# Retention, mLSTM and S5 mixing block with a gated feed-forward

A Trainium2 kernel in Tile, and a series of changes to it. Each change is traced through the code, then its result is given.

Weight blocks are loaded on the sync queue into `wraw`; ScalarE copies each to an F32R high part and VectorE subtracts to get the low part, and `chunk(i)` runs these three stages a few items ahead of the matmuls. Activations are split the same way, so one `ps` holds the main sum in columns `:T` and the corrections in `T:`, which `fm_evac` adds. Mixer heads, norms and evacuations are Python generators that `pump` steps by modelled clocks (`clk`), and their order of stepping is the order in which instructions are written. The `room` counters keep PSUM tiles from being requested before earlier ones are evacuated. After the output projection the manual schedule is closed and the feed-forward runs under Tile's own scheduling.

## The inputs

The reference program's inputs, by name, type and shape:

~~~text
x: float32 [1, 256, 2048]
norm1_w: float32 [1, 2048]
w_in: float32 [1, 2048, 5900]
mlstm_conv_w: float32 [1, 4, 1536]
mlstm_conv_b: float32 [1, 1536]
mlstm_gate_b: float32 [1, 12]
ret_gn_w: float32 [1, 768]
mlstm_gn_w: float32 [1, 768]
s5_A_re: float32 [1, 32, 64]
s5_A_im: float32 [1, 32, 64]
s5_log_step: float32 [1, 32]
s5_B_re: float32 [1, 32, 64, 16]
s5_B_im: float32 [1, 32, 64, 16]
s5_C_re: float32 [1, 32, 16, 64]
s5_C_im: float32 [1, 32, 16, 64]
s5_D: float32 [1, 512]
s5_glu_w: float32 [1, 512, 512]
s5_glu_b: float32 [1, 512]
w_out: float32 [1, 2048, 2048]
norm2_w: float32 [1, 2048]
ffn_w_up: float32 [1, 2048, 11264]
ffn_conv_w: float32 [1, 3, 11264]
ffn_conv_b: float32 [1, 11264]
ffn_w_down: float32 [1, 5632, 2048]
final_norm_w: float32 [2048]
~~~

## The kernel

This version passes the check below. Parts that the changes do not touch are left out, as marked.

~~~python
import math
from contextlib import ExitStack
import numpy as np
import concourse.bass as bass
import concourse.tile as tile
from concourse import mybir
from concourse._compat import with_exitstack
F32 = mybir.dt.float32
F32R = mybir.dt.float32r
I32 = mybir.dt.int32
AF = mybir.ActivationFunctionType
ALU = mybir.AluOpType
T = 256
DM = 2048
KT = DM // 128
H6 = 6
DFF = 5632
NFF = DFF // 128
EPS = 1e-6
CH = 1024
_PP = {}
_n = 0
# ... lines 23 to 26 left out
NPP = _n
NP0 = _PP["n2"][0]
QK_ORDER = [0, 6, 1, 7, 2, 8, 3, 9, 4, 10, 5, 11]
@with_exitstack
def kernel_body(ctx: ExitStack, tc: tile.TileContext, a: dict, out: bass.AP):
    nc = tc.nc
    ADD, SUB, MUL, MAX = ALU.add, ALU.subtract, ALU.mult, ALU.max
    const = ctx.enter_context(tc.tile_pool(name="const", bufs=1))
    tiny = ctx.enter_context(tc.tile_pool(name="tiny", bufs=1))
    wraw = ctx.enter_context(tc.tile_pool(name="wraw", bufs=4))
    whi = ctx.enter_context(tc.tile_pool(name="whi", bufs=4))
    wlo = ctx.enter_context(tc.tile_pool(name="wlo", bufs=3))
    p2 = ctx.enter_context(tc.tile_pool(name="p2", bufs=47))
    p1 = ctx.enter_context(tc.tile_pool(name="p1", bufs=25))
    ps_a = ctx.enter_context(tc.tile_pool(name="ps_a", bufs=4, space=bass.MemoryType.PSUM))
    ps_m = ctx.enter_context(tc.tile_pool(name="ps_m", bufs=1, space=bass.MemoryType.PSUM))
    uid = [0]
    def name(p):
        uid[0] += 1
        return f"{p}_{uid[0]}"
    def s2(dt=F32):
        return p2.tile([128, 512], dt, tag="s2", name=name("s2"))
    def s1(dt=F32):
        return p1.tile([128, 256], dt, tag="s1", name=name("s1"))
    def acc_t():
        if not auto[0]:
            need("acc")
            room["acc"] -= 1
        return ps_a.tile([128, 512], F32, tag="acc", name=name("acc"))
    def mis_t():
        return ps_m.tile([128, 512], F32, tag="mis", bufs=2, name=name("mis"))
    def tn(shape, dt=F32):
        n = name("t")
        return tiny.tile(list(shape), dt, tag=n, name=n)
    def tp(shape, dt=F32):
        n = int(np.prod(shape[1:]))
        return tiny.tile(list(shape), dt, tag=f"tmp{n}", bufs=10, name=name("tp"))
# ... lines 64 to 66 left out
    def lat():
        return "dve", clk.dve + 0.13
    def finish(gen):
        while True:
            try:
                next(gen)
            except StopIteration as e:
                return e.value
    def free(ap):
        return int(np.prod(ap.shape[1:]))
# ... lines 77 to 96 left out
    class Act:
        @staticmethod
        def copy(o, i):
            clk.act += 0.1 + 0.00083 * free(o)
            return nc.scalar.copy(o, i)
        @staticmethod
        def activation(o, i, fn, **kw):
            clk.act += 0.19 + 0.00083 * free(o)
            return nc.scalar.activation(o, i, fn, **kw)
    V, S = Vec(), Act()
    def mm(o, lhsT, rhs, start, stop, par=1):
        fast = lhsT.dtype == F32R
        clk.pe += max(free(o) / 2400.0, 0.107) * (1 if fast else 4 if free(o) > 64 else 2) / par
        nc.tensor.matmul(o, lhsT=lhsT, rhs=rhs, start=start, stop=stop)
    def tr(o, i, ident):
        clk.pe += 0.11
        nc.tensor.transpose(o, i, ident)
    hi_tasks, lo_tasks = [], []
    room = {"mis": 2, "pair": 1, "half": 0, "acc": 4, "s4": 8}
    def take(key, n=1):
        return "obj", lambda: room[key] >= n
    def need(key, n=1):
        while room[key] < n:
            clk.pe += 0.25
            pump()
    def add(gen, hi=False):
        (hi_tasks if hi else lo_tasks).append([gen, ("dve", 0.0)])
    def step(lst, t):
        try:
            t[1] = next(t[0])
        except StopIteration:
            lst.remove(t)
    def pump(slack=None, until=None):
        lim = clk.pe + (SLACK if slack is None else slack) if until is None else until
        at_most = 0.5 if slack is None else slack
        while True:
            soon = None
            for lst in (hi_tasks, lo_tasks):
                for t in lst:
                    kind, at = t[1]
                    if kind == "obj":
                        ok = at()
                    elif kind == "pe":
                        ok = at <= clk.pe
                    elif kind == "act":
                        ok = at <= clk.dve and clk.act < clk.pe + at_most
                    else:
                        ok = at <= clk.dve
                        if not ok:
                            soon = at if soon is None else min(soon, at)
                    if ok and (lst is hi_tasks or clk.dve < lim):
                        step(lst, t)
                        break
                else:
                    continue
                break
            else:
                if soon is not None and soon <= lim:
                    clk.dve = soon
                    continue
                clk.dve = max(clk.dve, min(lim, clk.pe) - 1.0)
                return
    def drain():
        while hi_tasks or lo_tasks:
            n = len(hi_tasks) + len(lo_tasks)
            was = [t[1] for t in hi_tasks + lo_tasks]
            pump(1e9)
            if was == [t[1] for t in hi_tasks + lo_tasks]:
                clk.pe += 0.5
    pp0 = const.tile([128, NP0], F32, name="pp0")
    pp1 = const.tile([128, NPP - NP0], F32, name="pp1")
    ident = const.tile([128, 128], F32, name="ident")
    onesm = const.tile([128, 128], F32, name="onesm")
    def P(key, i=None, j=None):
        lo, hi = _PP[key]
        pp = pp0
        if lo >= NP0:
            pp, lo, hi = pp1, lo - NP0, hi - NP0
        if i is None:
            return pp[:, lo:hi]
        return pp[:, lo + i:lo + (i + 1 if j is None else j)]
    items = []
    def add_stream(ap, n, step=CH):
        first = len(items)
        for c in range(0, n, step):
            items.append((ap[:, c:min(c + step, n)], min(step, n - c)))
        return first
    items += [(a["wu"][:, 512 * i:512 * (i + 1)], 512) for i in range(2)]
    add_stream(a["wu"][:, CH:], KT * 512 - CH)
    st_fm = [None] * 4 + [add_stream(a["wfm"][f], KT * 128) for f in range(6)]
    st_tm = [add_stream(a["wtm0"], KT * 396, 2 * 396)]
    tm_cols = [396] + [384] * 7
    st_tm.append(add_stream(a["wtm"][0], KT * 384, 768))
    st_fm += [add_stream(a["wfm"][f], KT * 128) for f in range(6, 18)]
    st_tm += [add_stream(a["wtm"][i], KT * 384, 768) for i in range(1, 6)]
    st_tm.append(add_stream(a["wtm"][6], KT * 384, 768))
    LATE = 4
    PARTS = [[(0, 6), (6, 9)], [(9, 12)], [(12, 16)]]
    wo_first = {}
    for i, part in enumerate(PARTS):
        if i == len(PARTS) - 1:
            st_glu = add_stream(a["glu"], 4 * 512)
        for f in range(LATE):
            for k0, k1 in part:
                wo_first[f, k0] = add_stream(a["wout"][f][:, k0 * 128:k1 * 128], (k1 - k0) * 128)
    st_out = [None] * LATE + [add_stream(a["wout"][f], KT * 128) for f in range(LATE, 16)]
    st_up = [add_stream(a["wup"][f], KT * 128) for f in range(2 * NFF)]
    st_dn = [add_stream(a["wdn"][f], NFF * 128) for f in range(16)]
    raw, high, split, ready = {}, {}, {}, {}
    nxt = [0, 0, 0]
    LD, LH, LL = 5, 3, 2
    SLACK = 1.5
    HP = 300
    auto = [False]
    def loads_to(i):
        while nxt[0] <= min(i, len(items) - 1):
            j = nxt[0]
            ap, n = items[j]
            t = wraw.tile([128, CH], F32, tag="wr", name=f"wr{j}")
            nc.sync.dma_start(out=t[:, :n], in_=ap)
            clk.dma = max(clk.dma, clk.pe - 6.0) + n / 680.0
            raw[j] = t, clk.dma + 0.2
            nxt[0] += 1
    def highs_to(i):
        while nxt[1] <= min(i, len(items) - 1):
            j = nxt[1]
            loads_to(j)
            n = items[j][1]
            h = whi.tile([128, CH], F32R, tag="wh", name=f"wh{j}")
            clk.act = max(clk.act, raw[j][1])
            S.copy(h[:, :n], raw[j][0][:, :n])
            high[j] = (h, clk.act)
            nxt[1] += 1
    def lows_to(i):
        while nxt[2] <= min(i, len(items) - 1):
            j = nxt[2]
            highs_to(j)
            n = items[j][1]
            (t, _), (h, at) = raw.pop(j), high.pop(j)
            l = wlo.tile([128, CH], F32R, tag="wl", name=f"wl{j}")
            clk.dve = max(clk.dve, at + 0.1)
            V.tensor_tensor(l[:, :n], t[:, :n], h[:, :n], op=SUB)
            split[j] = (h, l)
            ready[j] = clk.dve + 0.1
            nxt[2] += 1
    def chunk(i, back=0):
        if auto[0]:
            with tc.high_priority(offset=HP):
                loads_to(i + LD)
                highs_to(i + LH)
                lows_to(i + LL)
        else:
            loads_to(i + LD)
            highs_to(i + LH - back)
            lows_to(i + LL - back)
        clk.pe = max(clk.pe, ready[i])
        return split.pop(i)
    def rsqrt_(q, shape):
# ... lines 255 to 273 left out
        return z
    def exp_(x, shape, lo=-87.0, hi=88.0):
        c = tp(shape)
        V.tensor_scalar(c, x, lo, hi, op0=MAX, op1=ALU.min)
        yield lat()
        n = tp(shape)
        V.tensor_scalar(n, c, 1.4426950408889634, 12582912.0, op0=MUL, op1=ADD)
        yield lat()
        V.tensor_scalar_add(n, n, -12582912.0)
        yield lat()
        f = tp(shape)
        V.scalar_tensor_tensor(f, n, -0.693145751953125, c, op0=MUL, op1=ADD)
        ni = tp(shape, I32)
        V.tensor_scalar(ni, n, 127.0, None, op0=ADD)
        yield lat()
        V.scalar_tensor_tensor(f, n, -1.42860682030941723e-6, f, op0=MUL, op1=ADD)
        V.tensor_scalar(ni, ni, 23, None, op0=ALU.logical_shift_left)
        yield lat()
        p = tp(shape)
        V.tensor_scalar(p, f, 1 / 5040, 1 / 720, op0=MUL, op1=ADD)
        yield lat()
        for k in (1 / 120, 1 / 24, 1 / 6, 0.5, 1.0, 1.0):
            V.tensor_tensor(p, p, f, op=MUL)
            yield lat()
            V.tensor_scalar_add(p, p, k)
            yield lat()
        r = tn(shape)
        V.tensor_tensor(r, p, ni.bitcast(F32), op=MUL)
        yield lat()
        return r
    sq_acc = {}
    def add_square(key, src):
        n = src.shape[-1]
        if key not in sq_acc:
            sq_acc[key] = s2() if n > T else s1()
            S.activation(sq_acc[key], src, AF.Square)
        else:
            sq = s2() if n > T else s1()
            S.activation(sq, src, AF.Square)
            V.tensor_tensor(sq_acc[key], sq_acc[key], sq, op=ADD)
    def norm_scale(key):
# ... lines 315 to 335 left out
        bc = const.tile([128, T], F32, tag="rbc", name=f"rbc{key}")
# ... lines 337 to 339 left out
    def split_scaled(dst, src, scale):
        S.activation(dst[:, :T], src, AF.Copy, scale=scale)
        V.scalar_tensor_tensor(dst[:, T:], src, scale, dst[:, :T], op0=MUL, op1=SUB)
    def fm_part(ps, hl, ks, k0, acts, nk):
        h, l = hl
        for k in ks:
            w = slice((k - k0) * 128, (k - k0 + 1) * 128)
            mm(ps, lhsT=h[:, w], rhs=acts[k], start=(k == 0), stop=False)
            mm(ps[:, T:], lhsT=l[:, w], rhs=acts[k][:, :T], start=False, stop=(k == nk - 1))
    def fm_tile(first, acts, nk=KT):
        ps = acc_t()
        per = CH // 128
        for c in range(0, nk, per):
            fm_part(ps, chunk(first + c // per), range(c, min(c + per, nk)), c, acts, nk)
            if not auto[0]:
                pump()
        return ps
    def fm_sum(ps):
        b = s1()
        S.copy(b, ps[:, T:])
        t = s1()
        V.tensor_tensor(t, ps[:, :T], b, op=ADD)
        return t
    def fm_evac(ps, kind="acc"):
        yield "dve", clk.pe + 0.1
        b = s1()
        clk.act = max(clk.act, clk.dve)
        S.copy(b, ps[:, T:])
        yield "dve", clk.act + 0.1
        t = s1()
        V.tensor_tensor(t, ps[:, :T], b, op=ADD)
        room[kind] += 1
        yield lat()
        return t
    def tm_tile(i, evac):
        first, n = st_tm[i], tm_cols[i]
        ps = [acc_t(), acc_t()]
        for k in range(KT):
            if k % 2 == 0:
                h, l = chunk(first + k // 2)
            w = slice((k % 2) * n, (k % 2 + 1) * n)
            for t in range(2):
                xh = xs[k][:, t * 128:(t + 1) * 128]
                xl = xs[k][:, T + t * 128:T + (t + 1) * 128]
                mm(ps[t][:, :n], lhsT=xh, rhs=h[:, w], start=(k == 0), stop=False)
                mm(ps[t][:, :n], lhsT=xh, rhs=l[:, w], start=False, stop=False)
                mm(ps[t][:, :n], lhsT=xl, rhs=h[:, w], start=False, stop=(k == KT - 1))
            if k % 2 == 1:
                pump()
        def task():
            yield "dve", clk.pe + 0.1
            clk.act = max(clk.act, clk.dve)
            for t in range(2):
                evac(t, ps[t])
                room["acc"] += 1
        add(task(), hi=True)
        pump()
    mix = {}
    st = {}
    def s5_params():
        sh = [128, 16]
        step_ = yield from exp_(P("ls"), sh)
        arg, th = tn(sh), tn(sh)
        V.tensor_tensor(arg, P("are"), step_, op=MUL)
        V.tensor_tensor(th, P("aim"), step_, op=MUL)
        c2 = math.floor((2.0 * math.pi - 6.28125) * 2.0 ** 20) / 2.0 ** 20
        c3 = 2.0 * math.pi - 6.28125 - c2
        def angle():
# ... lines 408 to 479 left out
        yield lat()
        V.tensor_tensor(fi, t3, t4, op=SUB)
        V.tensor_tensor(fr, fr, den, op=MUL)
        yield lat()
        V.tensor_tensor(fi, fi, den, op=MUL)
        yield lat()
        yield "obj", lambda: "late" in st
        braw, (cr, ci), ident, _ = st["late"]
        yield "dve", st["late"][3]
        frb = fr[:, :, None].to_broadcast([128, 16, 32])
        fib = fi[:, :, None].to_broadcast([128, 16, 32])
        br, bi = [b.rearrange("p (j c) -> p j c", j=16) for b in braw]
        o, tmp = [s2(), s2()], [s2(), s2()]
        v3 = "p (j c) -> p j c"
        for i, (b0, b1) in enumerate(((br, bi), (bi, br))):
            V.tensor_tensor(o[i].rearrange(v3, j=16), b0, frb, op=MUL)
            V.tensor_tensor(tmp[i].rearrange(v3, j=16), b1, fib, op=MUL)
            yield "dve", 0
        for i, op in enumerate((SUB, ADD)):
            V.tensor_tensor(o[i], o[i], tmp[i], op=op)
        yield "dve", 0
        ncr = s2()
        V.tensor_scalar(ncr, cr, -1.0, None, op0=MUL)
        V.tensor_scalar(ci, ci, -1.0, None, op0=MUL)
        yield "pe", clk.dve + 0.2
        bt = []
        for i in range(2):
            yield take("mis")
            ps = mis_t()
            for c in range(4):
                tr(ps[:, c * 128:(c + 1) * 128], o[i][:, c * 128:(c + 1) * 128], ident)
# ... lines 511 to 522 left out
        def square():
            V.tensor_tensor(tt, ei, ei, op=MUL)
            V.scalar_tensor_tensor(ei, ei, 2.0, er, op0=MUL, op1=MUL)
            yield lat()
            V.tensor_scalar(er, tt, -2.0, 1.0, op0=MUL, op1=ADD)
            yield lat()
        def double(cv, sv, js, n, m):
            erb = er[:, js][:, :, None].to_broadcast([128, n, m])
            eib = ei[:, js][:, :, None].to_broadcast([128, n, m])
            tw = [s1()[:, 0:n * m].rearrange("p (j c) -> p j c", j=n) for _ in range(2)]
            pairs = ((cv, sv, SUB), (sv, cv, ADD))
            for (src, oth, op), w in zip(pairs, tw):
                V.tensor_tensor(src[:, :, m:2 * m], src[:, :, 0:m], erb, op=MUL)
                V.tensor_tensor(w, oth[:, :, 0:m], eib, op=MUL)
            yield "dve", 0
            for (src, oth, op), w in zip(pairs, tw):
                V.tensor_tensor(src[:, :, m:2 * m], src[:, :, m:2 * m], w, op=op)
            yield "dve", 0
# ... lines 541 to 559 left out
    def s4():
        return p4.tile([128, 1024], F32, tag="s4", name=name("s4"))
    bu = {}
    def s5_inputs():
        yield "obj", lambda: "bt" in st
        for c in range(4):
            yield "obj", lambda: c in u_sb
            u = u_sb[c]
            for pr in range(2):
# ... lines 569 to 571 left out
                pj = ps_m.tile([128, 1024], F32, tag="pair", name=name("pj"))
# ... lines 573 to 653 left out
    def s5_gelu():
        yield "obj", lambda: len(y_sb) == 4
        gs, gl = [], []
        clk.act = max(clk.act, clk.dve)
        for c in range(4):
            g = s1()
            S.activation(g, y_sb[c], AF.Gelu_apprx_tanh)
            d = s2(F32R)
            S.copy(d[:, :T], g)
            gs.append(d)
            gl.append(g)
        hgb = tn([128, 4])
        V.tensor_scalar(hgb, P("gb"), 0.5, None, op0=MUL)
        yield "dve", clk.act + 0.1
        for c in range(4):
            V.tensor_tensor(gs[c][:, T:], gl[c], gs[c][:, :T], op=SUB)
        st.update(gs=gs, g=gl, hgb=hgb, gs_at=clk.dve)
    def glu_evac(f, ps):
        z = yield from fm_evac(ps, "mis")
        clk.act = max(clk.act, clk.dve)
        t = s1()
        S.activation(t, z, AF.Tanh, bias=st["hgb"][:, f:f + 1], scale=0.5)
        yield "dve", clk.act + 0.1
        o = s1()
        V.scalar_tensor_tensor(o, t, 1.0, st["g"][f], op0=ADD, op1=MUL)
        d = s2(F32R)
        clk.act = max(clk.act, clk.dve)
        S.activation(d[:, :T], o, AF.Copy, scale=0.5)
        yield "dve", clk.act + 0.1
        V.scalar_tensor_tensor(d[:, T:], o, 0.5, d[:, :T], op0=MUL, op1=SUB)
        mix[12 + f] = d
    def head_norm(o_sb, gate, gw, base, extra=None):
        mv = tn([128, 2, 6, 2])
# ... lines 687 to 720 left out
        for half in range(2):
            yield "obj", lambda: (1, half) in gate
            yield "dve", clk.act + 0.1
            for t in range(2):
                y = o_sb[t, half]
                if base == 0:
                    V.tensor_tensor(y[:, :384], y[:, :384], gate[t, half][:, :384], op=MUL)
                else:
                    V.scalar_tensor_tensor(y[:, :384], gate[t, half][:, :384], 1.0, y[:, :384], op0=ADD, op1=MUL)
            yield "pe", clk.dve + 0.2
            for hh in range(3):
                h = half * 3 + hh
                yield take("mis")
                room["mis"] -= 1
                ps = mis_t()
                for t in range(2):
                    tr(ps[:, t * 128:(t + 1) * 128], o_sb[t, half][:, hh * 128:(hh + 1) * 128], ident)
                yield "dve", clk.pe + 0.2
                d = s2(F32R)
                clk.act = max(clk.act, clk.pe)
                S.activation(d[:, :T], ps[:, :T], AF.Copy, scale=gw[:, h:h + 1])
                yield "dve", clk.act + 0.1
                V.scalar_tensor_tensor(d[:, T:], ps[:, :T], gw[:, h:h + 1], d[:, :T], op0=MUL, op1=SUB)
                room["mis"] += 1
                mix[base + h] = d
    rqk = {}
    def rotate(ps, i):
        q = yield from fm_evac(ps)
        yield "obj", lambda: "cosr" in st
        sw = s1()
        clk.act = max(clk.act, clk.dve)
        for b in range(4):
            o = b ^ 1
            S.copy(sw[32 * b:32 * b + 32, :], q[32 * o:32 * o + 32, :])
        t1 = s1()
        V.tensor_tensor(t1, q, st["cosr"], op=MUL)
        yield "dve", clk.act + 0.1
        V.tensor_tensor(sw, sw, st["sinr"], op=MUL)
        yield lat()
        V.tensor_tensor(t1, t1, sw, op=ADD)
        rqk[i] = t1
    rv, rg, mvx, mo = {}, {}, {}, {}
    def ret_heads():
        yield "obj", lambda: len(rqk) == 6 and (1, 1) in rv
        dec, o_sb, sd = [], {}, {}
        for h in range(6):
            d = s2()
            nc.gpsimd.dma_start(out=d[:, :384], in_=a["decay"][h])
            dec.append(d)
        yield "dve", clk.dve + 2.0
        def scores(hp):
            yield "pe", clk.dve
            yield take("mis", 2)
            room["mis"] -= 2
            pss = [mis_t(), mis_t()]
            for lo, hi, kc, q0 in ((0, 256, 0, 0), (256, 384, 1, 128)):
                for e in range(2):
                    r = slice(64 * e, 64 * e + 64)
                    mm(pss[e][:, lo:hi], lhsT=rqk[3 + hp][r, kc * 128:(kc + 1) * 128], rhs=rqk[hp][r, q0:],
                       start=True, stop=True, par=2)
            yield "dve", clk.pe + 0.2
            for e in range(2):
                d = dec[2 * hp + e]
                V.tensor_tensor(d[:, :384], d[:, :384], pss[e][:, :384], op=MUL)
                sd[2 * hp + e] = d
            room["mis"] += 2
        yield from scores(0)
        yield from scores(1)
        for half in range(2):
            if half:
                yield from scores(2)
            yield "pe", clk.dve + 0.2
            yield take("mis", 2)
            room["mis"] -= 2
            po = [mis_t(), mis_t()]
            for i in range(3):
                h = half * 3 + i
                w = slice(i * 128, (i + 1) * 128)
                mm(po[0][:, w], lhsT=sd[h][:, 0:128], rhs=rv[0, half][:, w], start=True, stop=True)
                mm(po[1][:, w], lhsT=sd[h][:, 128:256], rhs=rv[0, half][:, w], start=True, stop=False)
                mm(po[1][:, w], lhsT=sd[h][:, 256:384], rhs=rv[1, half][:, w], start=False, stop=True)
            yield "dve", clk.pe
            for t in range(2):
                o = s2()
                S.copy(o[:, :384], po[t][:, :384])
                o_sb[t, half] = o
            room["mis"] += 2
        yield "dve", clk.act + 0.1
        yield from head_norm(o_sb, rg, P("rgn"), 0)
    def gates():
# ... lines 811 to 862 left out
        room["mis"] -= 1
        ps = mis_t()
        for t in range(2):
            tr(ps[:, t * 8:t * 8 + 6], am[:6, t * 128:(t + 1) * 128], ident[:6, :6])
            tr(ps[:, 16 + t * 8:16 + t * 8 + 6], fc[:6, t * 128:(t + 1) * 128], ident[:6, :6])
        yield "dve", clk.pe + 0.2
        asb = tn([128, 2, 6])
# ... lines 870 to 873 left out
        room["mis"] += 1
        yield lat()
        em = yield from exp_(nm, [128, 2, 6])
        st.update(asb=asb, em=em, mx=mx)
    mq = {}
    def conv_task(ps, taps, w, bias, rbc):
        t = yield from fm_evac(ps)
        V.tensor_tensor(t, t, rbc, op=MUL)
        yield "dve", clk.dve + 0.1
        y = s1()
        clk.act = max(clk.act, clk.dve)
        S.activation(y, t, AF.Identity, scale=w[:, taps - 1:taps], bias=bias)
        yield "dve", clk.act + 0.1
        for d in range(1, taps):
            V.scalar_tensor_tensor(y[:, d:], t[:, :T - d], w[:, taps - 1 - d:taps - d], y[:, d:], op0=MUL, op1=ADD)
            yield lat()
        clk.act = max(clk.act, clk.dve)
        return y
    def qk_task(ps, i):
        y = yield from conv_task(ps, 4, P("cw", 4 * i, 4 * i + 4), P("cb", i), st["rbc"])
        S.activation(y, y, AF.Silu)
        mq[i] = y
    def ml_heads():
        o_sb, wt = {}, {}
        den = tn([128, 2, 6])
        yield "obj", lambda: "late" in st
        mask = s2()
        nc.sync.dma_start(out=mask[:, :384], in_=a["mask"])
        for half in range(2):
            for i in range(3):
                h = half * 3 + i
                yield "obj", lambda: "mx" in st and h in mq and 6 + h in mq
                yield "pe", clk.dve
                yield take("mis", 2)
                room["mis"] -= 2
                pm, pq = mis_t(), mis_t()
                one = ident[:6, h:h + 1].to_broadcast([6, 128])
                mm(pm[:, 0:256], lhsT=one, rhs=st["mx"][:6, :], start=True, stop=True)
                mm(pm[:, 256:384], lhsT=one, rhs=st["mx"][:6, 128:], start=True, stop=True)
                mm(pq[:, 0:256], lhsT=mq[6 + h][:, 0:128], rhs=mq[h], start=True, stop=True)
                mm(pq[:, 256:384], lhsT=mq[6 + h][:, 128:256], rhs=mq[h][:, 128:], start=True, stop=True)
                yield "dve", clk.pe - 0.5
                w = s2()
                V.tensor_tensor(w[:, :384], mask[:, :384], pm[:, :384], op=SUB)
                clk.act = max(clk.act, clk.dve)
                S.activation(w[:, 0:256], w[:, 0:256], AF.Exp, bias=st["asb"][:, 0, h:h + 1])
                S.activation(w[:, 256:384], w[:, 256:384], AF.Exp, bias=st["asb"][:, 1, h:h + 1])
                yield "dve", clk.act + 0.1
                V.tensor_tensor(w[:, :384], w[:, :384], pq[:, :384], op=MUL)
                room["mis"] += 2
                wt[h] = w
            yield "obj", lambda: (1, half) in mvx
            yield "pe", clk.dve + 0.2
            yield take("mis", 2)
            room["mis"] -= 2
            po = [mis_t(), mis_t()]
            for i in range(3):
                h = half * 3 + i
                w = slice(i * 130, i * 130 + 129)
                v0, v1 = mvx[0, half][:, w], mvx[1, half][:, w]
                mm(po[0][:, w], lhsT=wt[h][:, 0:128], rhs=v0, start=True, stop=True)
                mm(po[1][:, w], lhsT=wt[h][:, 128:256], rhs=v0, start=True, stop=False)
                mm(po[1][:, w], lhsT=wt[h][:, 256:384], rhs=v1, start=False, stop=True)
            yield "dve", clk.pe + 0.2
            for t in range(2):
                o = s2()
                pv = po[t][:, 0:390].rearrange("p (h d) -> p h d", h=3)
                S.copy(o[:, :384].rearrange("p (h d) -> p h d", h=3), pv[:, :, 0:128])
                V.tensor_copy(den[:, t, half * 3:half * 3 + 3], pv[:, :, 128])
                o_sb[t, half] = o
            room["mis"] += 2
        yield "dve", clk.act + 0.1
        c = tn([128, 2, 6])
        V.scalar_tensor_tensor(c, den, -1.0, den, op0=MUL, op1=MAX)
        yield lat()
        V.tensor_tensor(c, c, st["em"], op=MAX)
        yield lat()
        V.reciprocal(c, c)
        yield lat()
        hg = tn([128, 6])
        V.tensor_scalar(hg, P("mgn"), 0.5, None, op0=MUL)
        yield from head_norm(o_sb, mo, hg, 6, extra=c)
    phase1 = ExitStack()
    p4 = phase1.enter_context(tc.tile_pool(name="p4", bufs=8))
    manual = ctx.enter_context(ExitStack())
    manual.enter_context(tc.manual_schedule())
    nc.scalar.dma_start(out=pp0, in_=a["pp"][:, :NP0])
    nc.gpsimd.memset(onesm, 1.0)
    clk.dma += 0.15
    warm = mis_t()
    for _ in range(11):
        mm(warm[:, :128], lhsT=onesm, rhs=onesm, start=True, stop=True)
    clk.pe = 5.6
    xr, xat = [None] * 8, {}
    def load_x(k, n):
        c = k // 2
        if xr[c] is None:
            xr[c] = s2()
        w = slice((k % 2) * T, (k % 2 + n) * T)
        nc.sync.dma_start(out=xr[c][:, w], in_=a["x"][c][:, w])
        clk.dma += 0.37 * n
        for i in range(n):
            xat[k + i] = clk.dma + 0.3
    for k, n in ((0, 1), (1, 1), (2, 2), (4, 2)):
        load_x(k, n)
        loads_to(nxt[0])
    add(ret_heads())
    add(gates())
    add(ml_heads())
    add(s5_params())
    add(s5_inputs())
    for c in range(4):
        add(s5_group(c))
    add(s5_gelu())
    def u_evac(f, ps):
        t = yield from fm_evac(ps, "acc" if f < 2 else "half")
        room["pair"] += f == 3
        yield "obj", lambda: "rbc" in st
        V.tensor_tensor(t, t, st["rbc"], op=MUL)
        u_sb[f] = t
    def first_norm():
        r, bc = yield from norm_scale(1)
        rh = tn([128, 2])
        V.tensor_scalar(rh, r, 0.5, None, op0=MUL)
        for i in range(2):
            V.tensor_tensor(rot[:, i * T:(i + 1) * T], rot[:, i * T:(i + 1) * T], bc, op=MUL)
        st.update(r=r, rh=rh, rbc=bc, cosr=rot[:, :T], sinr=rot[:, T:])
    xs, ups = [], [acc_t(), acc_t()]
    room["pair"] -= 1
    pair = ps_m.tile([128, 1024], F32, tag="pair", name=name("u"))
    ups += [pair[:, :512], pair[:, 512:]]
    clk.dve = 3.3
    clk.act = 2.8
    for j in range(9):
        ks = [j] if j < 2 else [2 * j - 2, 2 * j - 1]
        pump(until=max(raw[j][1], xat[ks[-1]]))
        if j > 1:
            highs_to(j)
        clk.act = max(clk.act, xat[ks[-1]])
        for k in ks:
            d = s2(F32R)
            S.activation(d[:, :T], xr[k // 2][:, (k % 2) * T:(k % 2 + 1) * T], AF.Copy, scale=P("n1", k))
            xs.append(d)
        if j > 1:
            lows_to(j)
        clk.dve = max(clk.dve, clk.act + 0.1)
        for k in ks:
            V.scalar_tensor_tensor(xs[k][:, T:], xr[k // 2][:, (k % 2) * T:(k % 2 + 1) * T], P("n1", k),
                                   xs[k][:, :T], op0=MUL, op1=SUB)
        lows_to(j)
        if j < 5:
            load_x(2 * j + 6, 2)
            loads_to(nxt[0])
        elif j == 5:
            nc.sync.dma_start(out=ident, in_=a["ident"])
            rot = s2()
            nc.sync.dma_start(out=rot, in_=a["rot"])
            raws = [s2() for _ in range(4)]
            for i in range(2):
                nc.sync.dma_start(out=raws[i], in_=a["s5b"][i])
                nc.sync.dma_start(out=raws[2 + i], in_=a["s5c"][i])
            nc.sync.dma_start(out=pp1, in_=a["pp"][:, NP0:])
            clk.dma += 5.5
            st["late"] = raws[:2], raws[2:], ident, clk.dma + 1.0
        else:
            loads_to(nxt[0])
        clk.pe = max(clk.pe, clk.dve + 0.1)
        hl = split.pop(j)
        for i, k in enumerate(ks):
            for f in range(4):
                o = slice(i * 512 + f * 128, i * 512 + (f + 1) * 128)
                fm_part(ups[f], [z[:, o] for z in hl], [k], k, xs, KT)
    def squares():
        sqs = []
        for c in range(8):
            sq = s2()
            S.activation(sq, xr[c], AF.Square)
            sqs.append(sq)
            yield "dve", clk.act + 0.1
            if c > 0:
                V.tensor_tensor(sqs[0], sqs[0], sq, op=ADD)
        sq_acc[1] = sqs[0]
        yield from first_norm()
    for f in range(4):
        add(u_evac(f, ups[f]), hi=True)
    add(squares(), hi=True)
    for i in range(6):
        add(rotate(fm_tile(st_fm[4 + i], xs), i), hi=True)
    while "r" not in st:
        clk.pe += 0.25
        pump()
    r1, r1h = st["r"], st["rh"]
    def gated(fn, dst, half, sc):
        def f(t, ps):
            d = s2()
            S.activation(d[:, :384], ps[:, :384], fn, scale=sc[:, t:t + 1])
            dst[t, half] = d
        return f
    def rv0_evac(t, ps):
        if t == 0:
            st["gt"] = tn([128, 2, 12])
        V.scalar_tensor_tensor(st["gt"][:, t, :], ps[:, 0:12], r1[:, t:t + 1], P("gate"), op0=MUL, op1=ADD)
        rv[t, 0] = s2()
        S.activation(rv[t, 0][:, :384], ps[:, 12:396], AF.Copy, scale=r1[:, t:t + 1])
        st[f"gt{t}"] = True
    def mv_evac(half):
        def f(t, ps):
            d = s2()
            v3 = d[:, 0:390].rearrange("p (h d) -> p h d", h=3)
            nc.gpsimd.memset(v3[:, :, 128:130], 1.0)
            S.activation(v3[:, :, 0:128], ps[:, :384].rearrange("p (h d) -> p h d", h=3), AF.Copy,
                         scale=r1[:, t:t + 1])
            mvx[t, half] = d
        return f
    tm_tile(0, rv0_evac)
    tm_tile(1, gated(AF.Copy, rv, 1, r1))
    for n, i in enumerate(QK_ORDER):
        add(qk_task(fm_tile(st_fm[10 + n], xs), i), hi=True)
    tm_tile(2, mv_evac(0))
    tm_tile(3, mv_evac(1))
    tm_tile(4, gated(AF.Silu, rg, 0, r1))
    tm_tile(5, gated(AF.Silu, rg, 1, r1))
    tm_tile(6, gated(AF.Tanh, mo, 0, r1h))
    tm_tile(7, gated(AF.Tanh, mo, 1, r1h))
    x1, xs2, xres = {}, {}, {}
    def out_evac(f, ps):
        t = yield from fm_evac(ps)
        V.tensor_tensor(t, t, xres[f // 2][:, (f % 2) * T:(f % 2 + 1) * T], op=ADD)
        x1[f] = t
        yield "dve", clk.dve
        d = s2(F32R)
        clk.act = max(clk.act, clk.dve)
        S.activation(d[:, :T], t, AF.Copy, scale=P("n2", f))
        sq = s1()
        S.activation(sq, t, AF.Square)
        yield "dve", clk.act + 0.1
        V.scalar_tensor_tensor(d[:, T:], t, P("n2", f), d[:, :T], op0=MUL, op1=SUB)
        if 2 in sq_acc:
            V.tensor_tensor(sq_acc[2], sq_acc[2], sq, op=ADD)
        else:
            sq_acc[2] = sq
        xs2[f] = d
    def get_x(f):
        if f % 2 == 0:
            xres[f // 2] = s2()
            nc.sync.dma_start(out=xres[f // 2], in_=a["x"][f // 2])
    def glu():
        while "gs" not in st:
            clk.pe += 0.5
            pump()
        hls = [chunk(st_glu), chunk(st_glu + 1, 1)]
        for f in range(4):
            need("mis")
            room["mis"] -= 1
            ps = mis_t()
            for k in range(4):
                h, l = hls[k // 2]
                w = slice((k % 2) * 512 + f * 128, (k % 2) * 512 + (f + 1) * 128)
                mm(ps, lhsT=h[:, w], rhs=st["gs"][k], start=(k == 0), stop=False)
                mm(ps[:, T:], lhsT=l[:, w], rhs=st["gs"][k][:, :T], start=False, stop=(k == 3))
            add(glu_evac(f, ps), hi=True)
            pump()
    wps = [acc_t() for f in range(LATE)]
    for i, part in enumerate(PARTS):
        if i == len(PARTS) - 1:
            glu()
        while any(k not in mix for k in range(part[0][0], part[-1][1])):
            clk.pe += 0.5
            pump()
        for f in range(LATE):
            for k0, k1 in part:
                fm_part(wps[f], chunk(wo_first[f, k0]), range(k0, k1), k0, mix, KT)
                pump()
            if i == len(PARTS) - 1:
                get_x(f)
                add(out_evac(f, wps[f]), hi=True)
                pump()
    for f in range(LATE, 16):
        get_x(f)
        add(out_evac(f, fm_tile(st_out[f], mix)), hi=True)
        pump()
    drain()
    xs2 = [xs2[f] for f in range(16)]
    manual.close()
    phase1.close()
    auto[0] = True
    pg = ctx.enter_context(tc.tile_pool(name="pg", bufs=14))
    def conv_silu(ps, taps, w, bias, rbc):
        t = fm_sum(ps)
        V.tensor_tensor(t, t, rbc, op=MUL)
        y = s1()
        S.activation(y, t, AF.Identity, scale=w[:, taps - 1:taps], bias=bias)
        for d in range(1, taps):
            V.scalar_tensor_tensor(y[:, d:], t[:, :T - d], w[:, taps - 1 - d:taps - d], y[:, d:], op0=MUL, op1=ADD)
        return y
    gact = []
    for i in range(NFF):
        pv = fm_tile(st_up[2 * i], xs2)
        pgt = fm_tile(st_up[2 * i + 1], xs2)
        if i == 0:
            rbc2 = finish(norm_scale(2))[1]
# ... lines 1175 to 1179 left out
        d = pg.tile([128, 512], F32R, tag="g", name=f"g{i}") if i < 14 else s2(F32R)
# ... lines 1181 to 1212 left out
def layout(inputs):
    g = {k: np.asarray(v) for k, v in inputs.items()}
    c = np.ascontiguousarray
    def fm(w):
        k, m = w.shape
        return c(w.reshape(k // 128, 128, m // 128, 128).transpose(2, 1, 0, 3)).reshape(m // 128, 128, k)
    def tmaj(w):
        k, m = w.shape
        return c(w.reshape(k // 128, 128, m).transpose(1, 0, 2)).reshape(128, -1)
    def col(v):
        return v.reshape(-1, 128).T
    w = g["w_in"][0]
    rq, rk, rv, rg, qk, mv, mo, gt, u = np.split(w, np.cumsum([384, 384, 768, 768, 1536, 768, 768, 12]), axis=1)
    a = {}
    a["x"] = c(g["x"][0].T.reshape(8, 2, 128, T).transpose(0, 2, 1, 3)).reshape(8, 128, 2 * T)
    qk = qk.reshape(DM, 12, 128)[:, QK_ORDER].reshape(DM, 1536)
    a["wu"] = tmaj(u)
    a["wfm"] = fm(np.concatenate([rq, rk, qk], axis=1))
    a["wtm0"] = tmaj(np.concatenate([gt, rv[:, :384]], axis=1))
    rest = [rv[:, 384:], mv[:, :384], mv[:, 384:], rg[:, :384], rg[:, 384:], mo[:, :384], mo[:, 384:]]
    a["wtm"] = np.stack([tmaj(r) for r in rest])
    a["glu"] = tmaj(g["s5_glu_w"][0])
    a["wout"] = fm(g["w_out"][0])
    up = g["ffn_w_up"][0]
    pair = lambda z: np.stack([z[..., :DFF].reshape(z.shape[:-1] + (NFF, 128)),
                               z[..., DFF:].reshape(z.shape[:-1] + (NFF, 128))], axis=-2).reshape(z.shape)
    a["wup"] = fm(pair(up))
    a["wdn"] = fm(g["ffn_w_down"][0])
    st = lambda z: z.reshape(16, 2, 64).transpose(1, 2, 0).reshape(128, 16)
    ls = np.repeat(g["s5_log_step"][0][:, None], 64, axis=1)
    cw, fw = g["mlstm_conv_w"][0], pair(g["ffn_conv_w"][0])
    taps = lambda z, k: z.reshape(k, -1, 128).transpose(2, 1, 0).reshape(128, -1)
    parts = {"n1": col(g["norm1_w"][0]), "n2": col(g["norm2_w"][0]), "nf": col(g["final_norm_w"]),
             "cw": taps(cw, 4), "cb": col(g["mlstm_conv_b"][0]), "rgn": col(g["ret_gn_w"][0]),
             "mgn": col(g["mlstm_gn_w"][0]), "fw": taps(fw, 3), "fb": col(pair(g["ffn_conv_b"][0])),
             "sd": col(g["s5_D"][0]), "gb": col(g["s5_glu_b"][0]), "are": st(g["s5_A_re"][0]),
             "aim": st(g["s5_A_im"][0]), "ls": st(ls), "gate": np.tile(g["mlstm_gate_b"][0], (128, 1))}
    a["pp"] = np.concatenate([parts[n] for n in _PP], axis=1)
    def blocks(b):
        z = np.zeros((2, 64, 16, 2, 16), np.float32)
        for i in range(2):
            z[i, :, :, i, :] = b.reshape(16, 2, 64, 16)[:, i].transpose(1, 0, 2)
        return z.reshape(128, 512)
    a["s5b"] = np.stack([blocks(g["s5_B_re"][0]), blocks(g["s5_B_im"][0])])
# ... lines 1257 to 1259 left out
def kernel(**inputs):
# ... lines 1261 to 1264 left out
    for name, arr in layout(inputs).items():
        arrays[f"in_{name}_dram"] = arr
        aps[name] = nc.dram_tensor(f"in_{name}_dram", arr.shape, mybir.dt.from_np(arr.dtype),
                                   kind="ExternalInput").ap()
    out = nc.dram_tensor("out_0_dram", (8, 128, 2 * T), F32, kind="ExternalOutput").ap()
# ... lines 1270 to 1275 left out
~~~

## The check

Each version is built for the chip and then run in the instruction-level simulator with its race detector on. The run must end, and the outputs must be finite and agree with the reference within bounds. A version can fail by a data race (a PSUM bank conflict among them), a semaphore race, a deadlock, NaN or inf, wrong values, a read of memory that it has not written, or a refusal by the build. The simulator fills memory that was never written with NaN and refuses most reads of bytes that still belong to an earlier tile. Tile gives a tile its slot at its first write; tiles of one tag take their slots in the order in which the code first writes them, while other ready work may be reordered; a deadlock over slots is found when the kernel is built.

## Change 1, to the kernel above

~~~diff
--- before.py
+++ after.py
@@ -167,6 +167,7 @@
     pp1 = const.tile([128, NPP - NP0], F32, name="pp1")
     ident = const.tile([128, 128], F32, name="ident")
     onesm = const.tile([128, 128], F32, name="onesm")
+    identr = const.tile([128, 128], F32R, name="identr")
     def P(key, i=None, j=None):
         lo, hi = _PP[key]
         pp = pp0
@@ -181,8 +182,10 @@
         for c in range(0, n, step):
             items.append((ap[:, c:min(c + step, n)], min(step, n - c)))
         return first
-    items += [(a["wu"][:, 512 * i:512 * (i + 1)], 512) for i in range(2)]
-    add_stream(a["wu"][:, CH:], KT * 512 - CH)
+    NS = 4
+    items += [(a["wu"][:, 512 * i:512 * (i + 1)], 512) for i in range(NS)]
+    add_stream(a["wu"][:, NS * 512:], (KT - NS) * 512)
+    NU = len(items)
     st_fm = [None] * 4 + [add_stream(a["wfm"][f], KT * 128) for f in range(6)]
     st_tm = [add_stream(a["wtm0"], KT * 396, 2 * 396)]
     tm_cols = [396] + [384] * 7
@@ -371,6 +374,15 @@
         room[kind] += 1
         yield lat()
         return t
+    def fm_join(ps):
+        yield "dve", clk.pe + 0.1
+        b = s1(F32R)
+        clk.act = max(clk.act, clk.dve)
+        S.copy(b, ps[:, T:])
+        yield "pe", clk.act + 0.15
+        mm(ps[:, :T], lhsT=identr, rhs=b, start=False, stop=True)
+        yield "dve", clk.pe + 0.2
+        return ps[:, :T]
     def tm_tile(i, evac):
         first, n = st_tm[i], tm_cols[i]
         ps = [acc_t(), acc_t()]
@@ -669,10 +681,11 @@
             V.tensor_tensor(gs[c][:, T:], gl[c], gs[c][:, :T], op=SUB)
         st.update(gs=gs, g=gl, hgb=hgb, gs_at=clk.dve)
     def glu_evac(f, ps):
-        z = yield from fm_evac(ps, "mis")
+        z = yield from fm_join(ps)
         clk.act = max(clk.act, clk.dve)
         t = s1()
         S.activation(t, z, AF.Tanh, bias=st["hgb"][:, f:f + 1], scale=0.5)
+        room["mis"] += 1
         yield "dve", clk.act + 0.1
         o = s1()
         V.scalar_tensor_tensor(o, t, 1.0, st["g"][f], op0=ADD, op1=MUL)
@@ -745,7 +758,7 @@
                 mix[base + h] = d
     rqk = {}
     def rotate(ps, i):
-        q = yield from fm_evac(ps)
+        q = yield from fm_join(ps)
         yield "obj", lambda: "cosr" in st
         sw = s1()
         clk.act = max(clk.act, clk.dve)
@@ -754,6 +767,7 @@
             S.copy(sw[32 * b:32 * b + 32, :], q[32 * o:32 * o + 32, :])
         t1 = s1()
         V.tensor_tensor(t1, q, st["cosr"], op=MUL)
+        room["acc"] += 1
         yield "dve", clk.act + 0.1
         V.tensor_tensor(sw, sw, st["sinr"], op=MUL)
         yield lat()
@@ -877,8 +891,10 @@
         st.update(asb=asb, em=em, mx=mx)
     mq = {}
     def conv_task(ps, taps, w, bias, rbc):
-        t = yield from fm_evac(ps)
-        V.tensor_tensor(t, t, rbc, op=MUL)
+        p = yield from fm_join(ps)
+        t = s1()
+        V.tensor_tensor(t, p, rbc, op=MUL)
+        room["acc"] += 1
         yield "dve", clk.dve + 0.1
         y = s1()
         clk.act = max(clk.act, clk.dve)
@@ -974,9 +990,10 @@
         clk.dma += 0.37 * n
         for i in range(n):
             xat[k + i] = clk.dma + 0.3
-    for k, n in ((0, 1), (1, 1), (2, 2), (4, 2)):
-        load_x(k, n)
-        loads_to(nxt[0])
+    kts = [[j] if j < NS else [2 * j - NS, 2 * j - NS + 1] for j in range(NU)]
+    for j in range(4):
+        load_x(kts[j][0], len(kts[j]))
+        loads_to(j)
     add(ret_heads())
     add(gates())
     add(ml_heads())
@@ -1004,8 +1021,7 @@
     ups += [pair[:, :512], pair[:, 512:]]
     clk.dve = 3.3
     clk.act = 2.8
-    for j in range(9):
-        ks = [j] if j < 2 else [2 * j - 2, 2 * j - 1]
+    for j, ks in enumerate(kts):
         pump(until=max(raw[j][1], xat[ks[-1]]))
         if j > 1:
             highs_to(j)
@@ -1021,10 +1037,10 @@
             V.scalar_tensor_tensor(xs[k][:, T:], xr[k // 2][:, (k % 2) * T:(k % 2 + 1) * T], P("n1", k),
                                    xs[k][:, :T], op0=MUL, op1=SUB)
         lows_to(j)
-        if j < 5:
-            load_x(2 * j + 6, 2)
-            loads_to(nxt[0])
-        elif j == 5:
+        if j + 4 < NU:
+            load_x(kts[j + 4][0], len(kts[j + 4]))
+        loads_to(j + 4)
+        if j + 4 == NU:
             nc.sync.dma_start(out=ident, in_=a["ident"])
             rot = s2()
             nc.sync.dma_start(out=rot, in_=a["rot"])
@@ -1035,8 +1051,6 @@
             nc.sync.dma_start(out=pp1, in_=a["pp"][:, NP0:])
             clk.dma += 5.5
             st["late"] = raws[:2], raws[2:], ident, clk.dma + 1.0
-        else:
-            loads_to(nxt[0])
         clk.pe = max(clk.pe, clk.dve + 0.1)
         hl = split.pop(j)
         for i, k in enumerate(ks):
@@ -1053,6 +1067,7 @@
             if c > 0:
                 V.tensor_tensor(sqs[0], sqs[0], sq, op=ADD)
         sq_acc[1] = sqs[0]
+        S.copy(identr, ident)
         yield from first_norm()
     for f in range(4):
         add(u_evac(f, ups[f]), hi=True)
~~~

The change adds the two halves of a PSUM result by a matmul against a new F32R identity in `fm_join`, used by `rotate`, `conv_task` and `glu_evac`, and loads the first four `wu` blocks singly. Two things are to be checked: whether `identr` is written before every matmul in `fm_join` that reads it, and whether each `ps` keeps its slot until its last reader is issued.

`identr` has one writer, `S.copy(identr, ident)` in `squares()`. It stands after eight iterations that each issue a 512-column square and then `yield "dve", clk.act + 0.1`. The first readers are the `rotate` tasks. In `fm_join` they pass `yield "dve", clk.pe + 0.1` and `yield "pe", clk.act + 0.15` to reach the `mm`; the wait for `"cosr"` comes after it. No condition names the copy.

The first `chunk` after the opening loop calls `highs_to(13)`. Item 13 is loaded behind `clk.dma += 5.5`, so `clk.act` stands more than `SLACK` ahead of `clk.pe`. Each chunk then adds 2.56 to the PE clock and a 0.95 copy to ScalarE's, which leaves a `pump` one or two squares of 0.61. Two chunks finish the first tile, the third `pump` issues its copy into `b`, and the fourth issues its `mm` with squares still outstanding.

The `ps` slots hold: `room["acc"] += 1` and `room["mis"] += 1` each follow the last reader. That first `mm`, however, takes as weights an `identr` that nothing has written.

Verdict: it reads memory that it has not written, or goes out of bounds.

Result: the version read memory that it had not written, or went out of bounds.

~~~text
RuntimeError: Attempt to read data for sbuf tensor identr_86 (id: 10) accessed memory that's uninitialized
~~~

## Change 2, to the kernel above

~~~diff
--- before.py
+++ after.py
@@ -181,8 +181,10 @@
         for c in range(0, n, step):
             items.append((ap[:, c:min(c + step, n)], min(step, n - c)))
         return first
-    items += [(a["wu"][:, 512 * i:512 * (i + 1)], 512) for i in range(2)]
-    add_stream(a["wu"][:, CH:], KT * 512 - CH)
+    NS = 4
+    items += [(a["wu"][:, 512 * i:512 * (i + 1)], 512) for i in range(NS)]
+    add_stream(a["wu"][:, NS * 512:], (KT - NS) * 512)
+    NU = len(items)
     st_fm = [None] * 4 + [add_stream(a["wfm"][f], KT * 128) for f in range(6)]
     st_tm = [add_stream(a["wtm0"], KT * 396, 2 * 396)]
     tm_cols = [396] + [384] * 7
@@ -974,9 +976,10 @@
         clk.dma += 0.37 * n
         for i in range(n):
             xat[k + i] = clk.dma + 0.3
-    for k, n in ((0, 1), (1, 1), (2, 2), (4, 2)):
-        load_x(k, n)
-        loads_to(nxt[0])
+    kts = [[j] if j < NS else [2 * j - NS, 2 * j - NS + 1] for j in range(NU)]
+    for j in range(4):
+        load_x(kts[j][0], len(kts[j]))
+        loads_to(j)
     add(ret_heads())
     add(gates())
     add(ml_heads())
@@ -1004,8 +1007,7 @@
     ups += [pair[:, :512], pair[:, 512:]]
     clk.dve = 3.3
     clk.act = 2.8
-    for j in range(9):
-        ks = [j] if j < 2 else [2 * j - 2, 2 * j - 1]
+    for j, ks in enumerate(kts):
         pump(until=max(raw[j][1], xat[ks[-1]]))
         if j > 1:
             highs_to(j)
@@ -1021,10 +1023,10 @@
             V.scalar_tensor_tensor(xs[k][:, T:], xr[k // 2][:, (k % 2) * T:(k % 2 + 1) * T], P("n1", k),
                                    xs[k][:, :T], op0=MUL, op1=SUB)
         lows_to(j)
-        if j < 5:
-            load_x(2 * j + 6, 2)
-            loads_to(nxt[0])
-        elif j == 5:
+        if j + 4 < NU:
+            load_x(kts[j + 4][0], len(kts[j + 4]))
+        loads_to(j + 4)
+        if j + 4 == NU:
             nc.sync.dma_start(out=ident, in_=a["ident"])
             rot = s2()
             nc.sync.dma_start(out=rot, in_=a["rot"])
@@ -1035,8 +1037,6 @@
             nc.sync.dma_start(out=pp1, in_=a["pp"][:, NP0:])
             clk.dma += 5.5
             st["late"] = raws[:2], raws[2:], ident, clk.dma + 1.0
-        else:
-            loads_to(nxt[0])
         clk.pe = max(clk.pe, clk.dve + 0.1)
         hl = split.pop(j)
         for i, k in enumerate(ks):
~~~

The change loads the first four blocks of `wu` as separate 512-column items and derives the opening loop's blocks, loads and iteration count from `kts` and `NU`. Two things are to be checked: whether the blocks in `kts[j]` are the ones that item `j` of `wu` holds, and whether `loads_to(j + 4)` only needs `wraw` slots whose readers have already been issued.

Items 0 to 3 are columns `512 * i:512 * (i + 1)`, one block each. `add_stream(a["wu"][:, NS * 512:], (KT - NS) * 512)` cuts the other 6144 columns into six items of 1024, so item 4 + c holds blocks 4 + 2c and 5 + 2c, and `NU` is 10. `kts[j]` is `[j]` below 4 and `[2 * j - NS, 2 * j - NS + 1]` from 4 on: `[4, 5]` at j = 4, `[14, 15]` at j = 9. The slice `o` reaches columns past 512 only when `ks` has two entries, which is only in the 1024-column items. Blocks and items agree.

`wraw` has four slots, filled by items 0 to 3 before the loop. In iteration j, `lows_to(j)` has issued both readers of item j, the ScalarE copy and the VectorE subtraction, before `loads_to(j + 4)` asks for one new tile. That tile needs the slot of item j and no later one. `load_x` for `kts[j + 4]` runs beside it, so each iteration's `xat` and `raw` entries exist when `pump` reads them.

Verdict: it passes the check.

Result: the version passed the check.

## Change 3, on top of change 2

~~~diff
--- before.py
+++ after.py
@@ -1005,19 +1005,17 @@
     room["pair"] -= 1
     pair = ps_m.tile([128, 1024], F32, tag="pair", name=name("u"))
     ups += [pair[:, :512], pair[:, 512:]]
-    clk.dve = 3.3
-    clk.act = 2.8
-    for j, ks in enumerate(kts):
-        pump(until=max(raw[j][1], xat[ks[-1]]))
-        if j > 1:
-            highs_to(j)
+    late = {}
+    for j in range(9):
+        ks = [j] if j < 2 else [2 * j - 2, 2 * j - 1]
+        pump(until=max(raw[j][1] if j in raw else 0.0, xat[ks[-1]]))
+        highs_to(j)
         clk.act = max(clk.act, xat[ks[-1]])
         for k in ks:
             d = s2(F32R)
             S.activation(d[:, :T], xr[k // 2][:, (k % 2) * T:(k % 2 + 1) * T], AF.Copy, scale=P("n1", k))
             xs.append(d)
-        if j > 1:
-            lows_to(j)
+        lows_to(j)
         clk.dve = max(clk.dve, clk.act + 0.1)
         for k in ks:
             V.scalar_tensor_tensor(xs[k][:, T:], xr[k // 2][:, (k % 2) * T:(k % 2 + 1) * T], P("n1", k),
~~~

The change replaces the opening loop over `kts` by nine iterations with their own formula for `ks`, removes the starting `clk.dve` and `clk.act` values, and calls `highs_to` and `lows_to` unconditionally before the low parts of `xs`. Two things are to be checked: whether the columns `z[:, o]` selects in item `j` hold the weights of block `k`, and whether the loop consumes all `NU` items of `wu`.

In the version it starts from, items 0 to 3 of `wu` are 512 columns wide, one block each, and two-block items begin at item 4. The new loop uses `ks = [j] if j < 2 else [2 * j - 2, 2 * j - 1]`, which treats item 2 as the first two-block item. Iterations 0 and 1 agree with the items. At j = 2, `ks` is `[2, 3]`, while `highs_to(2)` writes `h[:, :n]` with n = 512, so columns 512 to 1023 of that `[128, CH]` tile are never filled. Block 2 uses `o` from 0 to 511. Block 3 has i = 1, and `o` starts at `1 * 512 + f * 128`; the first `mm` in `fm_part` takes `h` there as `lhsT`.

At the second place, `NU` is 10 and the loop runs nine times, so item 9 is never consumed. From j = 3 on, the blocks in `ks` are no longer those of item j, which gives wrong sums. Both are met later: the matmul for block 3 in iteration 2 already reads unwritten columns of the high tile.

Verdict: it reads memory that it has not written, or goes out of bounds.

Result: the version read memory that it had not written, or went out of bounds.

~~~text
RuntimeError: Attempt to read data for sbuf tensor wh2_183 (id: 32) accessed memory that's uninitialized
~~~
